# A change to a kernel

A Trainium2 kernel in raw Bass. Each change is traced through the code before it is run; then its result is given, and at the end why.

## The inputs

From the reference program:

~~~python
D_MODEL = 1024
BATCH = 1
SEQ = 4096
DEPTH = 1
POOL_WIDTH = 256
POOL_GROUPS = 4
POOL_WINDOWS = (2, 4, 8, 16)
CONV_WIDTH = 256
CONV_KERNEL = 31
HEAD_DIM = 64
N_Q_HEADS = 8
N_KV_HEADS = 2
Q_PER_KV = N_Q_HEADS // N_KV_HEADS
ATTN_WIDTH = N_Q_HEADS * HEAD_DIM
KV_WIDTH = N_KV_HEADS * HEAD_DIM
WINDOW = 128
BLOCK = 128
D_MIX = POOL_WIDTH + CONV_WIDTH + ATTN_WIDTH
D_IN = 2 * POOL_WIDTH + 3 * CONV_WIDTH + 2 * ATTN_WIDTH + 2 * KV_WIDTH
EPS = 1e-6
kernel_name = "hybrid_pool_conv_swa_block"
_drawn_inputs = setup_inputs
def setup_inputs(seed: int = 0) -> dict:
    key = jax.random.key(seed)
    ks = jax.random.split(key, 14)
    f32 = jnp.float32
    gw = POOL_WIDTH // POOL_GROUPS
    x = jax.random.normal(ks[0], (BATCH, SEQ, D_MODEL), f32)
    ln_g = 1.0 + 0.05 * jax.random.normal(ks[1], (DEPTH, D_MODEL), f32)
    w_in = jax.random.normal(ks[2], (DEPTH, D_MODEL, D_IN), f32) * D_MODEL ** -0.5
    pool_w = jax.random.normal(ks[3], (DEPTH, POOL_GROUPS, gw, gw), f32) * gw ** -0.5
    pool_scale = 0.5 + 0.05 * jax.random.normal(ks[4], (DEPTH, POOL_WIDTH), f32)
    conv_dw = jax.random.normal(ks[5], (DEPTH, CONV_KERNEL, CONV_WIDTH), f32) * CONV_KERNEL ** -0.5
    conv_b = 0.02 * jax.random.normal(ks[6], (DEPTH, CONV_WIDTH), f32)
    conv_ln_g = 1.0 + 0.05 * jax.random.normal(ks[7], (DEPTH, CONV_WIDTH), f32)
    conv_ln_b = 0.02 * jax.random.normal(ks[8], (DEPTH, CONV_WIDTH), f32)
    conv_pw = jax.random.normal(ks[9], (DEPTH, CONV_WIDTH, CONV_WIDTH), f32) * CONV_WIDTH ** -0.5
    attn_sinks = 0.5 * jax.random.normal(ks[10], (DEPTH, N_Q_HEADS), f32)
    w_out = jax.random.normal(ks[11], (DEPTH, D_MIX, D_MODEL), f32) * D_MIX ** -0.5
    final_g = 1.0 + 0.05 * jax.random.normal(ks[12], (D_MODEL,), f32)
    return {"x": x, "ln_g": ln_g, "w_in": w_in, "pool_w": pool_w, "pool_scale": pool_scale,
            "conv_dw": conv_dw, "conv_b": conv_b, "conv_ln_g": conv_ln_g, "conv_ln_b": conv_ln_b,
            "conv_pw": conv_pw, "attn_sinks": attn_sinks, "w_out": w_out, "final_g": final_g}
def setup_inputs(seed=0):
    import zlib
    import numpy as np
    out = dict(_drawn_inputs(seed))
    spreads = {}
    factors = {'ln_g': 2.748,
     'pool_scale': 4.61,
     'conv_b': 8.0,
     'conv_ln_g': 5.353,
     'conv_ln_b': 31.468,
     'attn_sinks': 18.457}
    for name, (base, spread) in spreads.items():
        noise = np.random.default_rng([zlib.crc32(name.encode()), seed]).standard_normal(out[name].shape)
        drawn = base * np.exp(spread * noise) if base else spread * noise
        out[name] = __import__('jax').numpy.asarray(drawn.astype(out[name].dtype))
    for name, factor in factors.items():
        out[name] = (out[name] * factor).astype(out[name].dtype)
    return out
~~~

## The kernel

This version passes the check below. Parts that the changes do not touch are left out, as marked.

~~~python
from contextlib import ExitStack
import concourse.bass as bass
from concourse import mybir
F32 = mybir.dt.float32
F32R = mybir.dt.float32r
ALU = mybir.AluOpType
ACT = mybir.ActivationFunctionType
P = 128
D = 1024
S = 4096
KT = D // P
TB = 512
NB = S // TB
SUB = TB // P
# ... lines 15 to 17 left out
HEADS = 8
KV = 2
GROUP = HEADS // KV
# ... lines 21 to 41 left out
def need(engine, sem, count):
    if not isinstance(count, int) or count > 0:
        engine.wait_ge(sem, count)
class Carrier:
# ... lines 46 to 57 left out
    def dve_wait(self, dve, sem, count):
        dve.wait_ge(sem, count)
        if not isinstance(count, int):
            self.nc.vector.tensor_copy(self.next_cell(), self.cell[:, 0:1])
    def pool_wait(self, pool, sem, count):
        pool.wait_ge(sem, count)
        if not isinstance(count, int):
# ... lines 65 to 70 left out
class XStage:
    def __init__(self, nc, ctx, x, ln_g):
        self.nc, self.x, self.ln_g = nc, x, ln_g
        sb = lambda name, shape, dt=F32: ctx.enter_context(nc.sbuf_tensor(name, shape, dt))
        sem = lambda name: ctx.enter_context(nc.semaphore(name))
# ... lines 76 to 82 left out
        self.hi = sb("xT_hi", [P, KT, TB], F32R)
        self.lo = sb("xT_lo", [P, KT, TB], F32R)
# ... lines 85 to 92 left out
        self.hi_done = sem("xT_hi_done")
        self.lo_done = sem("xT_lo_done")
    def use(self, base, turn, squares):
        self.base, self.turn, self.squares = base, turn, squares
    def load(self, sp, n, block=None):
# ... lines 98 to 106 left out
    def square(self, act, n):
        n = self.base + n
        for s in range(SUB):
            act.wait_ge(self.loaded[s], 16 * n + 16)
            if not isinstance(n, int) or n > 0 or s > 0:
# ... lines 112 to 118 left out
    def scale(self, pool, n, carrier, rows=range(SUB)):
        nc, n = self.nc, self.base + n
        carrier.pool_wait(pool, self.squared, SUB * n + SUB)
        nc.gpsimd.tensor_scalar(self.meansq[:], self.sumsq[:], 1.0 / D, EPS, ALU.mult, ALU.add).then_inc(self.rstd_steps, 1)
# ... lines 123 to 125 left out
        for s in rows:
            nc.gpsimd.tensor_scalar(self.xs[:, s, :], self.xs[:, s, :], self.rstd[:, s:s + 1], 1.0,
                                    ALU.mult, ALU.mult).then_inc(self.scaled, 1)
    def scale_rows(self, dve, n, rows):
        dve.wait_ge(self.rstd_steps, 2 * n + 2)
        for s in rows:
            self.nc.vector.tensor_scalar(self.xs[:, s, :], self.xs[:, s, :], self.rstd[:, s:s + 1], None,
                                         ALU.mult).then_inc(self.scaled, 1)
    def transpose(self, pe, n, k):
        n = self.base + n
        if k == 0:
            pe.wait_ge(self.scaled, SUB * n + SUB)
            if isinstance(n, int) and n == 0:
                pe.wait_ge(self.ident_ready, 2)
        if k >= TURNS:
            pe.wait_ge(self.lo_done, KT * n + k - TURNS + 1)
# ... lines 142 to 145 left out
    def split_hi(self, act, n, k):
        n = self.base + n
        if isinstance(n, int) and n == 0 and k == 0:
            act.wait_ge(self.gain_loaded, 16)
        act.wait_ge(self.turned, KT * n + k + 1)
        self.nc.scalar.activation(self.hi[:, k, :], self.turn[k % TURNS][:], ACT.Copy,
                                  scale=self.gain[:, k:k + 1]).then_inc(self.hi_done, 1)
    def split_lo(self, dve, n, k):
        n = self.base + n
        dve.wait_ge(self.hi_done, KT * n + k + 1)
        self.nc.vector.scalar_tensor_tensor(out=self.lo[:, k, :], in0=self.turn[k % TURNS][:],
                                            scalar=self.gain[:, k:k + 1], in1=self.hi[:, k, :].bitcast(F32),
                                            op0=ALU.mult, op1=ALU.subtract).then_inc(self.lo_done, 1)
def split3(nc, out, w_hi, w_lo, x_hi, x_lo, first, last):
    nc.tensor.matmul(out, w_hi, x_hi, start=first, stop=False)
    nc.tensor.matmul(out, w_lo, x_hi, start=False, stop=False)
    return nc.tensor.matmul(out, w_hi, x_lo, start=False, stop=last)
class Weights:
    def __init__(self, nc, ctx, w_in, w_out):
        self.nc = nc
        self.plan = [(w_in, col, CHUNK, slot) for col, slot in (
            (COL_K, 0), (COL_Q, 1), (COL_Q + CHUNK, 2), (COL_GA, 3), (COL_GA + CHUNK, 4),
            (COL_CB, 1), (COL_CA, 2), (COL_U, 0), (COL_GP, 3), (COL_GC, 4))]
        self.plan += [(w_out, half * TB, TB, half * TB // CHUNK) for half in range(2)]
        self.hi_buf = ctx.enter_context(nc.sbuf_tensor("w_hi", [P, SLOTS, KT * CHUNK], F32R))
        self.lo_buf = ctx.enter_context(nc.sbuf_tensor("w_lo", [P, SLOTS, KT * CHUNK], F32R))
# ... lines 172 to 178 stand in the diff
    def hi(self, c):
        return self.chunk(self.hi_buf, c)
    def lo(self, c):
        return self.chunk(self.lo_buf, c)
    def use(self, landing):
        flat = lambda a: a if len(a.shape) == 2 else a.rearrange("p a b -> p (a b)")
        self.landing = {c: flat(a).rearrange("p (k c) -> p k c", k=KT) for c, a in landing.items()}
    def load(self, sp, c):
        matrix, first, cols, _ = self.plan[c]
        sp.dma_start(self.landing[c], matrix[0, :, first:first + cols].rearrange("(k p) c -> p k c", p=P)
                     ).then_inc(self.loaded[c], 16)
# ... lines 190 to 199 stand in the diff
def attention_phase(nc, st, w, y, y_stored, attn_sinks, y_scratch):
    ctx = ExitStack()
    with ctx:
        sb = lambda name, shape, dt=F32: ctx.enter_context(nc.sbuf_tensor("a_" + name, shape, dt))
        sem = lambda name: ctx.enter_context(nc.semaphore("a_" + name))
        pool_carrier = Carrier(nc, ctx, "a_pool_carrier")
        dve_carrier = Carrier(nc, ctx, "a_dve_carrier")
        bank = lambda name, shape: ctx.enter_context(nc.psum_tensor("a_" + name, shape, F32))
        proj = [bank(f"proj{b}", [P, TB]) for b in range(2)]
# ... lines 209 to 218 left out
        gate = sb("gate", [P, GROUP, TB])
        dist = gate[:, GROUP - 1, 0:2 * P]
        pT = sb("pT", [P, 2, KV, GROUP * P])
        bias = sb("bias", [P, HEADS, 2 * P])
        w.use({CHUNK_K: probs[:, 0], CHUNK_Q: probs[:, 1], CHUNK_Q + 1: y, CHUNK_G: pT.rearrange("p a b c -> p (a b c)"),
               CHUNK_G + 1: probs[:, 0], CHUNK_CB: st.xs[:, 0:2], CHUNK_CA: st.xs[:, 2:4]})
# ... lines 225 to 237 left out
        proj_full = sem("proj_full")
        proj_free = [sem("proj_free0"), sem("proj_free1")]
# ... lines 240 to 252 left out
        den_step = sem("den_step")
        probs_ready = sem("probs_ready")
        p_turned = sem("p_turned")
        pT_act = sem("pT_act")
# ... lines 257 to 262 stand in the diff
        def early(n, p):
            return isinstance(n, int) and n == 0 and p < SLOT["o3"]
        def filled(n, p):
            return USES * n + p + (1 if early(n, p) else 0)
        def earlier(n, p):
            return USES // 2 * n + p // 2 - (0 if p % 2 or early(n, p) else 1)
        def slot(name):
            return SLOT[name]
        halves = [slice(0, HD), slice(HD, P)]
        block = ctx.enter_context(nc.Block())
        @block.sync
        def _(sp):
            st.load(sp, 0)
            w.load(sp, CHUNK_K)
            st.load_gain(sp)
# ... lines 278 to 284 stand in the diff
                sp.dma_start(y_scratch[Y_ATTN:Y_ATTN + GROUP, :, bass.ds(n * TB, TB)].rearrange("t p c -> p t c"),
                             y[:]).then_inc(y_stored, 16)
            st.load(sp, 1)
            with sp.Fori(1, NB - 1) as n:
                st.load(sp, n + 1)
                store(n - 1)
            sp.wait_ge(st.turned, KT * NB)
# ... lines 292 to 298 stand in the diff
        def _(pool):
            carrier = pool_carrier
            carrier.prepare(pool)
            nc.gpsimd.iota(dist[:], pattern=[[-1, 2 * P]], base=P, channel_multiplier=1,
# ... lines 303 to 306 left out
            def alibi(lo, hi, steps):
                for h in range(HEADS):
                    last = nc.gpsimd.tensor_scalar(bias[:, h, lo:hi], dist[:, lo:hi], -(2.0 ** (-8.0 * (h + 1) / HEADS)),
                                                   1.0, ALU.mult, ALU.mult)
                last.then_inc(bias_step, 1)
                pool.wait_ge(bias_step, steps + 1)
                part = bias[:, :, lo:hi]
                nc.gpsimd.affine_select(out=part, in_=part, compare_op=ALU.is_ge, fill=MASKED, base=P - lo,
                                        pattern=[[0, HEADS], [-1, hi - lo]], channel_multiplier=1).then_inc(bias_step, 1)
                pool.wait_ge(bias_step, steps + 2)
                nc.gpsimd.affine_select(out=part, in_=part, compare_op=ALU.is_ge, fill=MASKED, base=WINDOW - 1 - P + lo,
                                        pattern=[[0, HEADS], [1, hi - lo]], channel_multiplier=-1).then_inc(bias_ready, 1)
# ... lines 319 to 321 left out
            def normalise(n, j):
                m, b = 4 * n + j, j % 2
                for kv in range(KV):
                    carrier.pool_wait(pool, den_step, 4 * m + 2 * kv + 2)
                    for t in range(GROUP):
                        h = kv * GROUP + t
                        last = nc.gpsimd.tensor_scalar(probs[:, b, h, :], probs[:, b, h, :], inv[:, b, h:h + 1], 0.5,
                                                       ALU.mult, ALU.mult)
                    last.then_inc(probs_ready, 1)
            def gate_output(n, at):
                pool.wait_ge(proj_free[at[1] % 2], earlier(*at) + 1)
                for t in range(GROUP):
                    last = nc.gpsimd.tensor_tensor(y[:, t, :], y[:, t, :], gate[:, t, :], ALU.mult)
                last.then_inc(gated, 1)
            def body(n):
                if not isinstance(n, int) or n > 0:
                    gate_output(n - 1, (n, slot("o3")))
                if not isinstance(n, int) or n < NB - 1:
                    st.scale(pool, n + 1, carrier)
                if isinstance(n, int) and n == 0:
# ... lines 342 to 351 left out
        def _(act):
            st.square(act, 0)
            w.split_hi(act, CHUNK_K)
            def copy_out(n, p, out):
                act.wait_ge(proj_full, filled(n, p))
                nc.scalar.activation(out, proj[p % 2][:], ACT.Copy).then_inc(proj_free[p % 2], 1)
            def q_hi(n, t):
                p = slot(f"q{t}")
                act.wait_ge(proj_full, filled(n, p))
                for odd in range(2):
                    head = 2 * t + odd
                    last = nc.scalar.activation(q[halves[head // GROUP], head, :], proj[p % 2][halves[odd], :], ACT.Copy,
                                                scale=HD ** -0.5)
                    last.then_inc(q_hi_done, 1)
            def exps(n, j, kv):
                m, b = 4 * n + j, j % 2
                heads = slice(kv * GROUP, (kv + 1) * GROUP)
                act.wait_ge(max_ready, 2 * m + kv + 1)
                nc.scalar.activation(sinkexp[:, b, heads], sinkdiff[:, b, heads], ACT.Exp)
                for t in range(GROUP):
                    h = kv * GROUP + t
# ... lines 373 to 378 left out
            def gate_tanh(n, t):
                p = slot(f"g{t}")
                act.wait_ge(proj_full, filled(n, p))
                nc.scalar.activation(tanh[:, t % 2, :], proj[p % 2][:], ACT.Tanh, scale=0.5).then_inc(tanh_done, 1)
            def body(n):
                first, final = isinstance(n, int) and n == 0, isinstance(n, int) and n == NB - 1
                for kk in range(KT):
# ... lines 386 to 393 stand in the diff
                else:
                    nc.scalar.activation(k_hi[:, :, 0:P], k_hi[:, :, TB:TB + P], ACT.Copy).then_inc(k_halo, 1)
                    act.wait_ge(k_halo, n)
                for kv in range(KV):
                    for rows in halves:
                        last = nc.scalar.activation(k_hi[rows, kv, P:], proj[slot("k") % 2][halves[kv], :], ACT.Copy)
                last.then_inc(k_hi_done, 1)
                if not first:
# ... lines 402 to 407 stand in the diff
                if not final:
                    st.square(act, n + 1)
                q_hi(n, 2)
                if first:
                    w.split_hi(act, CHUNK_G + 1)
                if final:
                    w.split_hi(act, CHUNK_CB)
                q_hi(n, 3)
                if final:
                    w.split_hi(act, CHUNK_CA)
                act.wait_ge(st.squared, SUB * NB if final else SUB * (n + 2))
                copy_out(n, slot("v"), vT)
                act.wait_ge(v_turned, n + 1)
                if not first:
# ... lines 422 to 438 left out
            act.wait_ge(proj_free[slot("g3") % 2], earlier(NB - 1, slot("g3")) + 1)
# ... lines 440 to 443 left out
        def _(dve):
# ... lines 445 to 450 left out
            w.split_lo(dve, CHUNK_K)
            dve.wait_ge(sinks_loaded, 16)
            def take_scores(n, j, kv):
                m, b = 4 * n + j, j % 2
                if isinstance(n, int) and n == 0 and kv == 0:
                    dve.wait_ge(bias_ready, 1 if j == 0 else 2)
                heads = slice(kv * GROUP, (kv + 1) * GROUP)
                carrier.dve_wait(dve, score_full, 2 * m + kv + 1)
                for h in range(kv * GROUP, (kv + 1) * GROUP):
# ... lines 460 to 464 left out
                nc.vector.tensor_scalar(negmax[:, b, heads], rowmax[:, b, heads], -1.0, None, ALU.mult).then_inc(row_step, 1)
                nc.vector.tensor_tensor(sinkdiff[:, b, heads], sinks[:, heads], rowmax[:, b, heads],
                                        ALU.subtract).then_inc(max_ready, 1)
            def invert(m, b, kv):
                heads = slice(kv * GROUP, (kv + 1) * GROUP)
# ... lines 470 to 477 left out
            def make_k_lo(n):
                p = slot("k")
                if not isinstance(n, int) or n > 0:
                    dve.wait_ge(proj_full, filled(n, p))
# ... lines 482 to 484 left out
                for kv in range(KV):
                    last = nc.vector.tensor_tensor(k_lo[halves[kv], P:], proj[p % 2][halves[kv], :],
                                                   k_hi[halves[kv], kv, P:].bitcast(F32), ALU.subtract)
                last.then_inc(proj_free[p % 2], 1)
            def make_q_lo(n, t):
                p = slot(f"q{t}")
                for odd in range(2):
                    head = 2 * t + odd
                    dve.wait_ge(q_hi_done, HEADS * n + head + 1)
                    kv = head // GROUP
                    last = nc.vector.scalar_tensor_tensor(
                        out=q[halves[1 - kv], head, :], in0=proj[p % 2][halves[odd], :], scalar=HD ** -0.5,
                        in1=q[halves[kv], head, :].bitcast(F32), op0=ALU.mult, op1=ALU.subtract)
                last.then_inc(proj_free[p % 2], 1)
            def gate_make(n, t):
                p = slot(f"g{t}")
                if t == 0:
                    need(dve, gated, n)
                dve.wait_ge(tanh_done, GROUP * n + t + 1)
                nc.vector.scalar_tensor_tensor(out=gate[:, t, :], in0=tanh[:, t % 2, :], scalar=1.0, in1=proj[p % 2][:],
                                               op0=ALU.add, op1=ALU.mult).then_inc(proj_free[p % 2], 1)
            def output(n, j, at):
                dve.wait_ge(proj_full, filled(*at))
                if j == 0:
                    need(dve, y_stored, 16 * n)
                nc.vector.tensor_copy(y[:, :, j * P:(j + 1) * P],
                                      proj[at[1] % 2][:].rearrange("p (t c) -> p t c", t=GROUP)).then_inc(proj_free[at[1] % 2], 1)
            def body(n):
                first, final = isinstance(n, int) and n == 0, isinstance(n, int) and n == NB - 1
                for kk in range(KT):
# ... lines 515 to 522 stand in the diff
                    pT_copy(4 * n - 1, 1)
                make_q_lo(n, 0)
# ... lines 525 to 531 stand in the diff
                        w.split_lo(dve, CHUNK_CB + t - 2)
                for j in range(SUB):
                    for kv in range(KV):
                        take_scores(n, j, kv)
# ... lines 536 to 544 left out
                    if j:
                        output(n, j - 1, (n, slot(f"o{j - 1}")))
            body(0)
            with dve.Fori(1, NB - 1) as n:
# ... lines 549 to 558 stand in the diff
                p = slot(name)
                c, half = (CHUNK_K, "kv".index(name)) if name in "kv" else \
                    ((CHUNK_Q if name[0] == "q" else CHUNK_G) + int(name[1]) // 2, int(name[1]) % 2)
# ... lines 562 to 568 stand in the diff
                    last = split3(nc, proj[p % 2][:], w.hi(c)[:, kk, cols], w.lo(c)[:, kk, cols], st.hi[:, kk, :],
                                  st.lo[:, kk, :], kk == 0, kk == KT - 1)
                    if between and kk < KT - 1:
                        between(kk)
                last.then_inc(proj_full, 1)
            def scores(n, j):
                m = 4 * n + j
                keys = slice(j * P, (j + 2) * P)
                for kv in range(KV):
                    need(pe, score_taken, 2 * (m - 1) + kv + 1)
                    rows = halves[kv]
                    for h in range(kv * GROUP, (kv + 1) * GROUP):
# ... lines 581 to 584 left out
            def turn_probs(m, j, kv):
                for kt in range(2):
# ... lines 587 to 589 left out
                    for t in range(GROUP):
                        last = nc.tensor.transpose(st.turn[kt][:, t * P:(t + 1) * P],
                                                   probs[:, j % 2, kv * GROUP + t, kt * P:(kt + 1) * P], st.ident[:])
# ... lines 593 to 595 left out
            def attend(m, j, at):
                p = at[1]
                need(pe, proj_free[p % 2], earlier(*at))
                pe.wait_ge(pT_act, 2 * m + 2)
                pe.wait_ge(pT_dve, 2 * m + 2)
                for kv in range(KV):
                    pairs = slice(kv * GROUP // 2 * P, (kv + 1) * GROUP // 2 * P)
                    for kt in range(2):
                        for odd in range(2):
                            weights = pT[:, kt, kv, :].rearrange("p (t o c) -> p t o c", o=2, c=P)[:, :, odd, :]
                            last = nc.tensor.matmul(proj[p % 2][halves[odd], pairs], v[:, j + kt, halves[kv]], weights,
                                                    start=(kt == 0), stop=(kt == 1))
                last.then_inc(proj_full, 1)
            def body(n):
                first = isinstance(n, int) and n == 0
# ... lines 611 to 613 left out
                if first:
                    project(n, "q0")
                else:
                    project(n, "q0", turning(4 * n - 1, 3, (3, 5)))
                    attend(4 * n - 1, 3, (n, slot("o3")))
                for name in ("q1", "q2", "q3", "v"):
                    project(n, name)
                for name in ("q2", "q3"):
                    pe.wait_ge(proj_free[slot(name) % 2], earlier(n, slot(name)) + 1)
                def turn_v(kk):
                    if kk == 2:
                        pe.wait_ge(proj_free[slot("v") % 2], earlier(n, slot("v")) + 1)
# ... lines 626 to 628 left out
                for j in range(SUB):
# ... lines 630 to 633 left out
                    else:
                        m = 4 * n + j - 1
                        project(n, f"g{j}", turning(m, j - 1, (3, 6) if j == 1 else (0, 3)))
                        attend(m, j - 1, (n, slot(f"o{j - 1}")))
# ... lines 638 to 643 left out
def mixer_phase(nc, st, w, y_out, y_stored, y_conv_stored, y_pool_stored, y_next, y_loaded, pool_w, pool_scale, conv_dw,
                conv_b, conv_ln_g, conv_ln_b, conv_pw, y_scratch):
    ctx = ExitStack()
    with ctx:
        sb = lambda name, shape, dt=F32: ctx.enter_context(nc.sbuf_tensor("m_" + name, shape, dt))
        sem = lambda name: ctx.enter_context(nc.semaphore("m_" + name))
        pool_carrier = Carrier(nc, ctx, "m_pool_carrier")
        dve_carrier = Carrier(nc, ctx, "m_dve_carrier")
        bank = lambda name, shape: ctx.enter_context(nc.psum_tensor("m_" + name, shape, F32))
        proj = [bank(f"proj{b}", [P, TB]) for b in range(2)]
# ... lines 654 to 656 left out
        w.use({CHUNK_U: y_next[:, 0:4], CHUNK_GP: y_next[:, 4:8], CHUNK_GC: y_next[:, 0:4], CHUNK_OUT: y_next,
               CHUNK_OUT + 1: st.xs})
        CHUNK_OF = {"cb": CHUNK_CB, "ca": CHUNK_CA, "u": CHUNK_U, "gp": CHUNK_GP, "gc": CHUNK_GC}
# ... lines 660 to 695 left out
        proj_full = sem("proj_full")
        proj_free = [sem("proj_free0"), sem("proj_free1")]
# ... lines 698 to 712 left out
        SLOT = {name: p for p, name in enumerate(
            ["cb0", "ca0", "cb1", "ca1", "u0", "u1", "pw0", "pw1", "gp0", "gp1", "gc0", "gc1", "po0", "po1"])}
        USES = len(SLOT)
        def early(n, p):
            return isinstance(n, int) and n == 0 and p < SLOT["pw0"]
        def filled(n, p):
            return USES * n + p + 1 - (0 if early(n, p) else 2)
        def earlier(n, p):
            return USES // 2 * n + p // 2 - (0 if early(n, p) else 1)
        block = ctx.enter_context(nc.Block())
        @block.sync
        def _(sp):
            w.load(sp, CHUNK_U)
            w.load(sp, CHUNK_GP)
            with nc.allow_non_contiguous_dma(reason="per-channel constants, once"):
                for i in range(2):
                    cols = slice(i * P, (i + 1) * P)
# ... lines 730 to 735 left out
            for g in range(4):
                half = slice(g % 2 * 64, g % 2 * 64 + 64)
                sp.dma_start(pool_map[half, g // 2, half], pool_w[0, g]).then_inc(small_loaded, 16)
            def store_pool(n):
                sp.wait_ge(y_pool_done, 2 * n + 2)
                sp.dma_start(y_scratch[Y_POOL:Y_POOL + 2, :, bass.ds(n * TB, TB)].rearrange("t p c -> p t c"),
                             y_pool[:]).then_inc(y_pool_stored, 16)
            def store_conv(n):
                sp.wait_ge(y_conv_done, 2 * n + 2)
# ... lines 745 to 751 stand in the diff
                st.load(sp, n + 1)
                store_conv(n - 1)
                store_pool(n)
            w.load(sp, CHUNK_OUT)
            sp.wait_ge(st.turned, KT * 2 * NB)
            w.load(sp, CHUNK_OUT + 1)
# ... lines 758 to 767 stand in the diff
        @block.gpsimd
        def _(pool):
            carrier = pool_carrier
            carrier.prepare(pool)
# ... lines 772 to 776 left out
            def window_sums(n):
                pool.wait_ge(proj_free[0], earlier(n, SLOT["u0"]) + 1)
                pool.wait_ge(proj_free[1], earlier(n, SLOT["u1"]) + 1)
# ... lines 780 to 792 left out
            def window_diffs(n):
                for i in range(2):
                    pool.wait_ge(means_done, 2 * n + i + 1)
                    if isinstance(n, int) and n == 0:
                        nc.gpsimd.tensor_tensor(diff[:, i, 0:HALO], diff[:, i, 0:HALO], widen[:, i, :],
                                                ALU.mult).then_inc(widen_ready, 1)
                        pool.wait_ge(widen_ready, 2 + i)
                    nc.gpsimd.tensor_tensor(diff[:, i, :], diff[:, i, :], u[:, i, HALO:], ALU.subtract).then_inc(diff_done, 1)
            def layer_norm_rstd(n):
                carrier.pool_wait(pool, meanvar_done, SUB * n + SUB)
                nc.gpsimd.tensor_scalar(var_eps[:], meanvar[:, :, 1], EPS, 1.0, ALU.add, ALU.mult).then_inc(rstd_step, 1)
                nc.gpsimd.tensor_scalar(neg_mean[:], meanvar[:, :, 0], -1.0, 1.0, ALU.mult, ALU.mult).then_inc(rstd_step, 1)
# ... lines 805 to 807 left out
                nc.gpsimd.tensor_tensor(ln_shift[:], neg_mean[:], ln_rstd[:], ALU.mult).then_inc(rstd_step, 1)
            def gate_conv(n, at):
                for i in range(2):
                    pool.wait_ge(proj_free[i], earlier(at[0], at[1] + i) + 1)
                    nc.gpsimd.tensor_tensor(y_conv[:, i, :], y_conv[:, i, :], gate_c[:, i, :], ALU.mult).then_inc(y_conv_done, 1)
            def gate_pool(n):
                for i in range(2):
                    pool.wait_ge(proj_free[i], earlier(n, SLOT[f"po{i}"]) + 1)
# ... lines 816 to 830 stand in the diff
                body(n, True)
            body(NB - 1, False)
            layer_norm_rstd(NB - 1)
            gate_conv(NB - 1, (NB, 0))
        @block.scalar
        def _(act):
            def from_proj(n, name, out, func, scale=1.0):
                p = SLOT[name]
                act.wait_ge(proj_full, filled(n, p))
                nc.scalar.activation(out, proj[p % 2][:], func, scale=scale).then_inc(proj_free[p % 2], 1)
# ... lines 841 to 850 left out
            def copy_conv(n, at):
                need(act, y_conv_stored, 16 * n)
                for i in range(2):
                    p = at[1] + i
                    act.wait_ge(proj_full, filled(at[0], p))
                    nc.scalar.activation(y_conv[:, i, :], proj[p % 2][:], ACT.Copy).then_inc(proj_free[p % 2], 1)
            def window_means(n):
                for i in range(2):
                    act.wait_ge(sums_done, 2 * n + i + 1)
                    for g in (2 * i, 2 * i + 1):
                        half = slice(g % 2 * 64, g % 2 * 64 + 64)
                        last = nc.scalar.activation(diff[half, i, :], sums[half, i, g % 2, HALO:], ACT.Copy,
                                                    scale=1.0 / POOL_WINDOWS[g])
                    last.then_inc(means_done, 1)
            def body(n, more):
                first, final = isinstance(n, int) and n == 0, isinstance(n, int) and n == NB - 1
                for kk in range(KT):
                    st.split_hi(act, n, kk)
                from_proj(n, "cb0", sig[:, 0, :], ACT.Tanh, 0.5)
                if first:
                    w.split_hi(act, CHUNK_U)
                if not first:
                    layer_norm_apply(n - 1)
                from_proj(n, "cb1", sig[:, 1, :], ACT.Tanh, 0.5)
                if first:
# ... lines 876 to 881 stand in the diff
                if first:
                    act.wait_ge(halo_zero, 2)
                else:
                    act.wait_ge(diff_done, 2 * n)
                    nc.scalar.activation(u[:, :, 0:HALO], u[:, :, TB:], ACT.Copy).then_inc(u_halo, 1)
# ... lines 887 to 894 stand in the diff
                    copy_conv(n - 1, (n, SLOT["pw0"]))
                    act.wait_ge(y_pool_done, 2 * n)
                from_proj(n, "gp0", gate_p[:, 0, :], ACT.Silu)
                window_means(n)
                from_proj(n, "gp1", gate_p[:, 1, :], ACT.Silu)
                if final:
                    w.split_hi(act, CHUNK_OUT + 1)
                if not first:
# ... lines 903 to 905 left out
                if first:
# ... lines 907 to 910 left out
                for i in range(2):
                    p = SLOT[f"po{i}"]
                    act.wait_ge(proj_full, filled(n, p))
                    nc.scalar.activation(y_pool[:, i, :], proj[p % 2][:], ACT.Copy).then_inc(proj_free[p % 2], 1)
# ... lines 915 to 922 left out
        def _(dve):
# ... lines 924 to 928 left out
            def prepare_constants():
                dve.wait_ge(small_loaded, SMALL)
                nc.vector.tensor_scalar(taps[:], taps[:], 0.5, None, ALU.mult).then_inc(taps_ready, 1)
                nc.vector.tensor_tensor(pool_lhs[:], pool_map[:], pscale[:], ALU.mult).then_inc(pool_lhs_ready, 1)
                dve.wait_ge(count_step, 2)
                for g, window in enumerate(POOL_WINDOWS):
                    half = slice(g % 2 * 64, g % 2 * 64 + 64)
                    nc.vector.tensor_scalar(count[half, g // 2, :], count[half, g // 2, :], 1.0 / window, 1.0, ALU.mult,
# ... lines 937 to 940 left out
            def glu(n, i):
                p = SLOT[f"ca{i}"]
                if not (isinstance(n, int) and n == 0):
# ... lines 944 to 947 left out
                dve.wait_ge(proj_free[b % 2], earlier(n, b) + 1)
                dve.wait_ge(proj_full, filled(n, p))
                nc.vector.scalar_tensor_tensor(out=h[:, i, PAD:], in0=sig[:, i, :], scalar=1.0, in1=proj[p % 2][:],
                                               op0=ALU.add, op1=ALU.mult).then_inc(proj_free[p % 2], 1)
            def tap(n, i, j):
                if j == 0:
                    p = SLOT[f"ca{i}"]
                    dve.wait_ge(proj_free[p % 2], earlier(n, p) + 1)
                    need(dve, conv_turned, 2 * n)
                    nc.vector.tensor_scalar(conv[:, i, :], h[:, i, 0:TB], taps[:, i, 0:1], conv_bias[:, i:i + 1],
                                            ALU.mult, ALU.add).then_inc(tap_done[i], 1)
                else:
                    dve.wait_ge(tap_done[i], TAPS * n + j)
                    nc.vector.scalar_tensor_tensor(out=conv[:, i, :], in0=h[:, i, j:j + TB], scalar=taps[:, i, j:j + 1],
                                                   in1=conv[:, i, :], op0=ALU.mult, op1=ALU.add).then_inc(tap_done[i], 1)
# ... lines 963 to 969 left out
            LEAD = 12
            ORDER = [(0, j) for j in range(LEAD)]
            for j in range(LEAD, TAPS):
                ORDER += [(0, j), (1, j - LEAD)]
            ORDER += [(1, j) for j in range(TAPS - LEAD, TAPS)]
            def some_taps(n, lo, hi):
                for i, j in ORDER[lo:hi]:
                    tap(n, i, j)
            def body(n):
                first = isinstance(n, int) and n == 0
                for kk in range(KT):
                    st.split_lo(dve, n, kk)
                if not first:
# ... lines 983 to 1002 stand in the diff
        def _(pe):
            def project(n, name, between=None):
                p, c = SLOT[name], CHUNK_OF[name[:-1]]
# ... lines 1006 to 1012 stand in the diff
                    last = split3(nc, proj[p % 2][:], w.hi(c)[:, kk, cols], w.lo(c)[:, kk, cols], st.hi[:, kk, :],
                                  st.lo[:, kk, :], kk == 0, kk == KT - 1)
                    if between:
                        between(kk)
                last.then_inc(proj_full, 1)
            def turn_conv(n):
                for i in range(2):
                    pe.wait_ge(tap_done[i], TAPS * n + TAPS)
                for b in range(2):
                    for s in (2 * b, 2 * b + 1):
                        for i in range(2):
                            last = nc.tensor.transpose(tok[b][:, s % 2, i * P:(i + 1) * P],
                                                       conv[:, i, s * P:(s + 1) * P], st.ident[:])
                    last.then_inc(conv_turned, 1)
# ... lines 1027 to 1032 left out
            def pointwise(n, at):
                pe.wait_ge(hs_done, 2 * n + 2)
                for o in range(2):
                    p = at[1] + o
                    need(pe, proj_free[p % 2], earlier(at[0], p))
                    for i in range(2):
                        last = nc.tensor.matmul(proj[p % 2][:], pw[:, i, o * P:(o + 1) * P], hs[:, i, :],
                                                start=(i == 0), stop=(i == 1))
                    last.then_inc(proj_full, 1)
            def map_pool(n):
                pe.wait_ge(diff_done, 2 * n + 2)
                if isinstance(n, int) and n == 0:
                    pe.wait_ge(pool_lhs_ready, 1)
                for i in range(2):
                    p = SLOT[f"po{i}"]
                    need(pe, proj_free[p % 2], earlier(n, p))
                    nc.tensor.matmul(proj[p % 2][:], pool_lhs[:, i, :], diff[:, i, :], start=True, stop=True).then_inc(proj_full, 1)
            def body(n):
                first = isinstance(n, int) and n == 0
                for kk in range(TURNS):
                    st.transpose(pe, n, kk)
                if not first:
                    turn_conv(n - 1)
# ... lines 1056 to 1059 left out
                if not first:
                    turn_z(n - 1)
                project(n, "u0")
                project(n, "u1")
                if first:
                    pe.wait_ge(small_loaded, SMALL)
# ... lines 1066 to 1074 stand in the diff
                body(n)
            body(NB - 1)
            turn_z(NB - 1)
            pointwise(NB - 1, (NB, 0))
def output_phase(nc, st, w, y_out, y, y_loaded, y_conv_stored, y_pool_stored, x, final_g, y_scratch, out):
    ctx = ExitStack()
    with ctx:
        sb = lambda name, shape, dt=F32: ctx.enter_context(nc.sbuf_tensor("o_" + name, shape, dt))
        sem = lambda name: ctx.enter_context(nc.semaphore("o_" + name))
        pool_carrier = Carrier(nc, ctx, "o_pool_carrier")
        y_hi = [sb("y_hi", [P, KT, TB], F32R), st.hi]
        y_lo = [sb("y_lo", [P, KT, TB], F32R), st.lo]
# ... lines 1087 to 1132 left out
        def _(pool):
# ... lines 1134 to 1137 left out
            def body(n, b):
                for s in range(SUB):
                    col = slice(s, s + 1)
                    carrier.pool_wait(pool, squared, SUB * n + s + 1)
                    nc.gpsimd.tensor_scalar(meansq[:, b, col], sumsq[:, b, col], 1.0 / D, EPS, ALU.mult,
# ... lines 1143 to 1149 left out
        def _(act):
# ... lines 1151 to 1160 left out
            def body(n, b, more):
                for s in range(SUB):
# ... lines 1163 to 1166 left out
                    if not isinstance(n, int) or n > 0 or s > 0:
# ... lines 1168 to 1170 left out
                if more > 1:
                    if isinstance(n, int) and n == NB - 3:
# ... lines 1173 to 1184 left out
        def _(dve):
            def split(n, b, k):
                dve.wait_ge(y_hi_done, KT * n + k + 1)
                nc.vector.tensor_tensor(y_lo[b][:, k, :], y[:, k, :], y_hi[b][:, k, :].bitcast(F32),
                                        ALU.subtract).then_inc(y_lo_done, 1)
# ... lines 1190 to 1194 left out
            def finish(n, b, s):
                dve.wait_ge(rstd_step, 2 * SUB * n + 2 * s + 2)
                if not isinstance(n, int) or n > 0 or s >= 2:
                    dve.wait_ge(stored[s % 2], 16 * 2 * n + 16 * (s // 2))
                nc.vector.scalar_tensor_tensor(out=res[:, s % 2, :], in0=xs[b][:, s, :], scalar=rstd[:, b, s:s + 1],
                                               in1=gain[:], op0=ALU.mult, op1=ALU.mult).then_inc(finished, 1)
            def body(n, b, more, uses):
                if uses is not None:
                    dve.wait_ge(x_loaded[b], uses)
                for s in range(SUB):
# ... lines 1205 to 1209 left out
                    for half in range(2):
                        cols = slice(half * TB, (half + 1) * TB)
                        dve.wait_ge(acc_full, 8 * n + 2 * s + half + 1)
                        nc.vector.tensor_tensor(xs[b][:, s, cols], acc[s % 2 * 2 + half][:], xs[b][:, s, cols],
# ... lines 1214 to 1223 left out
        def _(pe):
            def body(n, b):
                for s in range(SUB):
                    toks = slice(s * P, (s + 1) * P)
# ... lines 1228 to 1234 stand in the diff
                        for k in range(KT):
                            if s == 0 and half == 0:
                                pe.wait_ge(y_lo_done, KT * n + k + 1)
                            last = split3(nc, acc[bank][:], y_hi[b][:, k, toks], y_lo[b][:, k, toks],
# ... lines 1239 to 1250 left out
        sem = lambda name: ctx.enter_context(nc.semaphore(name))
# ... lines 1252 to 1278 left out
~~~

## The check

Each version is built for the chip and then run in the instruction-level simulator with its race detector on. The run must end, and the outputs must be finite and agree with the reference within bounds. A version can fail by a data race, a semaphore race, a deadlock, NaN or inf, wrong values, a read of memory that it has not written, or a refusal by the build. The simulator fills memory that was never written with NaN and refuses most reads of bytes that still belong to an earlier tile.

## Change 1, to the kernel above

~~~diff
--- before.py
+++ after.py
@@ -172,7 +172,7 @@
         sem = lambda name: ctx.enter_context(nc.semaphore(name))
         self.loaded = [sem(f"w_loaded{c}") for c in range(len(self.plan))]
         self.hi_done = sem("w_hi_done")
-        self.lo_done = sem("w_lo_done")
+        self.lo_done = [sem(f"w_lo_done{c}") for c in range(len(self.plan))]
     def chunk(self, buf, c):
         _, _, cols, slot = self.plan[c]
         return buf[:, slot:slot + cols // CHUNK].rearrange("p s c -> p (s c)").rearrange("p (k c) -> p k c", k=KT)
@@ -190,10 +190,14 @@
     def split_hi(self, act, c):
         act.wait_ge(self.loaded[c], 16)
         self.nc.scalar.activation(self.hi(c), self.landing[c], ACT.Copy).then_inc(self.hi_done, 1)
+    def split_lo_on_pool(self, pool, c):
+        pool.wait_ge(self.hi_done, c + 1)
+        self.nc.gpsimd.tensor_tensor(self.lo(c), self.landing[c], self.hi(c).bitcast(F32),
+                                     ALU.subtract).then_inc(self.lo_done[c], 1)
     def split_lo(self, dve, c):
         dve.wait_ge(self.hi_done, c + 1)
         self.nc.vector.tensor_tensor(self.lo(c), self.landing[c], self.hi(c).bitcast(F32),
-                                     ALU.subtract).then_inc(self.lo_done, 1)
+                                     ALU.subtract).then_inc(self.lo_done[c], 1)
 CHUNK_K, CHUNK_Q, CHUNK_G = 0, 1, 3
 CHUNK_CB, CHUNK_CA, CHUNK_U, CHUNK_GP, CHUNK_GC = 5, 6, 7, 8, 9
 CHUNK_OUT = 10
@@ -257,6 +261,7 @@
         pT_dve = sem("pT_dve")
         tanh_done = sem("tanh_done")
         gated = sem("gated")
+        tail_gated = sem("tail_gated")
         SLOT = {name: p for p, name in enumerate(
             ["k", "q0", "o3", "q1", "q2", "q3", "v", "g0", "g1", "o0", "g2", "o1", "g3", "o2"])}
         USES = len(SLOT)
@@ -278,7 +283,7 @@
             sp.dma_start(sinks[:], attn_sinks[0:1, :].to_broadcast([P, HEADS])).then_inc(sinks_loaded, 16)
             for c in range(CHUNK_Q, CHUNK_CB):
                 if c == CHUNK_G + 1:
-                    sp.wait_ge(w.lo_done, CHUNK_K + 1)
+                    sp.wait_ge(w.lo_done[CHUNK_K], 1)
                 w.load(sp, c)
             def store(n):
                 sp.wait_ge(gated, n + 1)
@@ -292,7 +297,7 @@
             w.load(sp, CHUNK_CB)
             w.load(sp, CHUNK_CA)
             store(NB - 2)
-            sp.wait_ge(w.lo_done, CHUNK_CA + 1)
+            sp.wait_ge(w.lo_done[CHUNK_CA], 1)
             st.load(sp, NB, 0)
             store(NB - 1)
         @block.gpsimd
@@ -386,8 +391,6 @@
                     st.split_hi(act, n, kk)
                     if first and kk == 3:
                         w.split_hi(act, CHUNK_Q)
-                if first:
-                    w.split_hi(act, CHUNK_Q + 1)
                 act.wait_ge(proj_full, filled(n, slot("k")))
                 if first:
                     act.wait_ge(halo_zero, 3)
@@ -402,6 +405,8 @@
                     pT_copy(4 * n - 1, 0)
                     pT_copy(4 * n - 1, 1)
                 q_hi(n, 0)
+                if first:
+                    w.split_hi(act, CHUNK_Q + 1)
                 q_hi(n, 1)
                 if first:
                     w.split_hi(act, CHUNK_G)
@@ -515,8 +520,6 @@
                     st.split_lo(dve, n, kk)
                     if first and kk == 3:
                         w.split_lo(dve, CHUNK_Q)
-                if first:
-                    w.split_lo(dve, CHUNK_Q + 1)
                 make_k_lo(n)
                 if not first:
                     pT_copy(4 * n - 1, 0)
@@ -525,7 +528,7 @@
                 if not first:
                     output(n - 1, 3, (n, slot("o3")))
                 for t in range(1, GROUP):
-                    if first and t > 1:
+                    if first:
                         w.split_lo(dve, CHUNK_Q + t)
                     make_q_lo(n, t)
                     if final and t >= 2:
@@ -549,10 +552,15 @@
                 body(n)
             body(NB - 1)
             pT_copy(4 * NB - 1, 0)
+            done, last = slice(0, (SUB - 1) * P), slice((SUB - 1) * P, TB)
+            for name in ("g3", "o2"):
+                dve.wait_ge(proj_free[slot(name) % 2], earlier(NB - 1, slot(name)) + 1)
+            nc.vector.tensor_tensor(y[:, :, done], y[:, :, done], gate[:, :, done], ALU.mult).then_inc(tail_gated, 1)
             pT_copy(4 * NB - 1, 1)
-            output(NB - 1, 3, (NB, 0))
-            dve.wait_ge(proj_free[0], earlier(NB, 0) + 1)
-            nc.vector.tensor_tensor(y[:], y[:], gate[:], ALU.mult).then_inc(gated, 1)
+            dve.wait_ge(proj_full, filled(NB, 0))
+            dve.wait_ge(tail_gated, 1)
+            nc.vector.tensor_tensor(y[:, :, last], proj[0][:].rearrange("p (t c) -> p t c", t=GROUP), gate[:, :, last],
+                                    ALU.mult).then_inc(gated, 1)
         @block.tensor
         def _(pe):
             def project(n, name, between=None):
@@ -562,7 +570,7 @@
                 cols = slice(half * P, (half + 1) * P)
                 need(pe, proj_free[p % 2], earlier(n, p))
                 if isinstance(n, int) and n == 0:
-                    pe.wait_ge(w.lo_done, c + 1)
+                    pe.wait_ge(w.lo_done[c], 1)
                 for kk in range(KT):
                     if name == "k":
                         pe.wait_ge(st.lo_done, st.lo_count(n, kk))
@@ -745,7 +753,7 @@
                 sp.dma_start(y_scratch[Y_CONV:Y_CONV + 2, :, bass.ds(n * TB, TB)].rearrange("t p c -> p t c"),
                              y_conv[:]).then_inc(y_conv_stored, 16)
             st.load(sp, 1)
-            sp.wait_ge(w.lo_done, CHUNK_U + 1)
+            sp.wait_ge(w.lo_done[CHUNK_U], 1)
             w.load(sp, CHUNK_GC)
             store_pool(0)
             with sp.Fori(1, NB - 1) as n:
@@ -758,10 +766,10 @@
             store_conv(NB - 2)
             for stored, count in ((y_stored, 16 * NB), (y_pool_stored, 16), (y_conv_stored, 16)):
                 sp.wait_ge(stored, count)
-            sp.wait_ge(w.lo_done, CHUNK_OUT + 1)
+            sp.wait_ge(w.lo_done[CHUNK_OUT], 1)
             sp.dma_start(y_next[:], y_scratch[:, :, 0:TB].rearrange("t p c -> p t c")).then_inc(y_loaded, 16)
             store_pool(NB - 1)
-            sp.wait_ge(w.lo_done, CHUNK_OUT + 2)
+            sp.wait_ge(w.lo_done[CHUNK_OUT + 1], 1)
             st.load(sp, NB, 0)
             store_conv(NB - 1)
         SMALL = 16 * (2 * 4 + 1 + 1 + 4)
@@ -816,15 +824,21 @@
                     nc.gpsimd.tensor_tensor(y_pool[:, i, :], y_pool[:, i, :], gate_p[:, i, :], ALU.mult).then_inc(y_pool_done, 1)
             def body(n, more):
                 if isinstance(n, int) and n == 0:
+                    for c in (CHUNK_U, CHUNK_GP):
+                        w.split_lo_on_pool(pool, c)
                     pool.wait_ge(widen_ready, 1)
                 else:
                     layer_norm_rstd(n - 1)
                 if more:
                     st.scale(pool, n + 1, carrier)
+                if isinstance(n, int) and n == 0:
+                    w.split_lo_on_pool(pool, CHUNK_GC)
                 window_sums(n)
                 if not isinstance(n, int) or n > 0:
                     gate_conv(n - 1, (n, SLOT["pw0"]))
                 window_diffs(n)
+                if isinstance(n, int) and n == NB - 1:
+                    w.split_lo_on_pool(pool, CHUNK_OUT)
                 gate_pool(n)
             body(0, True)
             with pool.Fori(1, NB - 1) as n:
@@ -876,6 +890,8 @@
                     w.split_hi(act, CHUNK_GP)
                 if more:
                     st.square(act, n + 1)
+                if first:
+                    w.split_hi(act, CHUNK_GC)
                 if not first:
                     norm_silu(n - 1)
                 act.wait_ge(proj_full, filled(n, SLOT["u0"]))
@@ -887,8 +903,6 @@
                     act.wait_ge(u_halo, n)
                 for i in range(2):
                     from_proj(n, f"u{i}", u[:, i, HALO:], ACT.Copy)
-                if first:
-                    w.split_hi(act, CHUNK_GC)
                 if final:
                     w.split_hi(act, CHUNK_OUT)
                 if not first:
@@ -983,20 +997,13 @@
                     layer_norm_stats(n - 1)
                 glu(n, 0)
                 if first:
-                    w.split_lo(dve, CHUNK_U)
                     prepare_constants()
                 some_taps(n, 0, LEAD)
                 glu(n, 1)
-                if first:
-                    w.split_lo(dve, CHUNK_GP)
-                some_taps(n, LEAD, 2 * LEAD)
-                if first:
-                    w.split_lo(dve, CHUNK_GC)
-                some_taps(n, 2 * LEAD, len(ORDER))
+                some_taps(n, LEAD, len(ORDER))
             body(0)
             with dve.Fori(1, NB) as n:
                 body(n)
-            w.split_lo(dve, CHUNK_OUT)
             layer_norm_stats(NB - 1)
             w.split_lo(dve, CHUNK_OUT + 1)
         @block.tensor
@@ -1006,7 +1013,7 @@
                 cols = slice(int(name[-1]) * P, int(name[-1]) * P + P)
                 need(pe, proj_free[p % 2], earlier(n, p))
                 if isinstance(n, int) and n == 0:
-                    pe.wait_ge(w.lo_done, c + 1)
+                    pe.wait_ge(w.lo_done[c], 1)
                 for kk in range(KT):
                     if name == "cb0":
                         pe.wait_ge(st.lo_done, st.lo_count(n, kk))
@@ -1066,9 +1073,9 @@
                 else:
                     pointwise(n - 1, (n, SLOT["pw0"]))
                 for name in ("gp0", "gp1", "gc0", "gc1"):
-                    if isinstance(n, int) and n == NB - 1 and name == "gc1":
-                        turn_conv(n)
                     project(n, name)
+                if isinstance(n, int) and n == NB - 1:
+                    turn_conv(n)
                 map_pool(n)
             body(0)
             with pe.Fori(1, NB - 1) as n:
@@ -1228,7 +1235,7 @@
                     for half in range(2):
                         w_hi, w_lo = w.hi(CHUNK_OUT + half), w.lo(CHUNK_OUT + half)
                         if isinstance(n, int) and n == 0 and s == 0:
-                            pe.wait_ge(w.lo_done, CHUNK_OUT + half + 1)
+                            pe.wait_ge(w.lo_done[CHUNK_OUT + half], 1)
                         bank = s % 2 * 2 + half
                         if not isinstance(n, int) or n > 0 or s >= 2:
                             pe.wait_ge(added, 8 * n + 2 * s + half - 3)
~~~

### Trace

1. Hunks in order.
- Weights: `lo_done` becomes twelve semaphores `w_lo_done{c}`, and `split_lo_on_pool` is new.
- Attention semaphores: `tail_gated` is new.
- Attention sync: two waits become per chunk.
- Attention scalar: `split_hi(CHUNK_Q + 1)` moves after `q_hi(n, 0)`.
- Attention vector: `split_lo(CHUNK_Q + 1)` moves into the `t` loop at t=1.
- Attention tail: the last `output` and the whole-`y` multiply become two partial multiplies.
- Attention tensor: the `project` wait becomes per chunk.
- Mixer sync: three waits become per chunk.
- Mixer pool: splits of U, GP, GC and OUT arrive.
- Mixer scalar: `split_hi(CHUNK_GC)` moves up.
- Mixer vector: four splits leave.
- Mixer tensor: the wait becomes per chunk, and the last `turn_conv` moves after gc1.
- Output tensor: the wait becomes per chunk.

2. `hi_done` is still one counter, and `wait_ge(self.hi_done, c + 1)` is right only if the scalar engine splits in chunk order. The printed order is K, Q (kk==3), Q+1 after `q_hi(n,0)`, G after `q_hi(n,1)`, G+1 after `q_hi(n,2)`, CB, CA; then U, GP, GC, OUT, OUT+1. That is 0 to 11, so the c-th split lifts it to c+1, and only that engine increments it. The counts hold.

3. Does each `lo_done[c]` get exactly one increment? Vector: K, Q (kk==3), t=1..3 with `CHUNK_Q + t` = 2, 3, 4, CB and CA at `CHUNK_CB + t - 2`, and OUT+1. Pool: U, GP, GC, OUT. All twelve are covered once. Every printed reader now indexes, so no wait is handed a list. Thirteen more semaphores are likely to fit, though the full total is not printed.

4. Does moving Q+1 make a cycle at n=0?
- Tensor: k, then q0 (c=1, `lo_done[1]` set at kk==3). q1 is slot 3 with earlier(0,3)=1, so it needs q0 freed. q2 needs `lo_done[2]`.
- Scalar: `q_hi(0,0)` needs proj_full 2, then splits Q+1, then `q_hi(0,1)`.
- Vector: `make_q_lo(0,0)` frees q0, then `split_lo(2)` waits hi_done 3, then `make_q_lo(0,1)`.
- hi_done 3 needs only q0 and the DMA, so q1, then q2, can go. G at t=2 needs hi_done 4, reached after q1; G+1 needs 5, reached after q2.

There is no ring.

5. Chunk Q+1 lands in `y`. Could `y` be overwritten before the later split reads it? The first writer is `output(0, 0, ...)` on the same vector queue, several waits later. It waits for proj_full of o0, and the tensor engine got there past q2's `pe.wait_ge(w.lo_done[c], 1)`. That closes the write after read through a semaphore. The scalar read precedes through hi_done.

6. Attention tail. NB=8, USES=14. g3 is slot 12: earlier(7,12)+1 = 49+6-1+1 = 55 on proj_free[0]. Even slots give 6 at n=0 (no o3) and 7 for each of seven more, 55 in all. o2 is slot 13: 49+6+1 = 56 on proj_free[1], with 7×8 = 56 uses. Both waits therefore need every increment so far, so all gates g0 to g3 and outputs o0 to o2 have completed before the multiply. The Trainium skill's VectorE page says the drain alone does not make a same-engine read after write safe; here the semaphores do it.

7. The tail's second half. filled(8,0) = 112; uses are 13+14×7 = 111, plus the last attend, 112. The multiply reads `proj[0]` viewed as [128,4,128], `gate[:, :, 384:512]`, and writes `y` columns 384 to 511. It has one PSUM input and one SBUF input, which the skill's PSUM page allows ("at most one tensor input from PSUM"). `tail_gated` ≥ 1 precedes it, so `gated`, reaching 8, covers both halves for `store(NB - 1)`. Pool supplied the first 7, and `gate_make` at n=7 already waited for gated 7, so the eighth is ordered.

8. The removed `output(NB-1, 3, (NB, 0))` also carried an increment of proj_free[0] to 56. Who waited for it? Only the removed `earlier(NB, 0) + 1`. The scalar tail waits 55, and the last attend needs earlier(8,0)=55. Nothing printed is starved. Its y_stored wait applied only at j == 0, so none is lost: output(7,0) waited 112.

9. Mixer pool at n=0. U waits hi_done 8 and GP 9. Scalar reaches GP after cb0 and cb1, which depend on tensor, CB and CA, not on pool. `count` work in lines 772 to 776 precedes `body`; those lines are not shown in full. Then `widen_ready` needs the vector's `prepare_constants`, which depends on `small_loaded` and `count_step`.

10. GC: pool first does `st.scale(1)`, needing `st.square(act, 1)`, which the scalar issues before `split_hi(GC)`. That split needs loaded[GC]; sync loads it after `lo_done[CHUNK_U]`, which pool gave at its start. No wait points back at pool's GC step. GC's landing reuses `y_next[:, 0:4]`: lo_done[U] follows pool's read, and pool followed the scalar's read through hi_done. Does the DMA of OUT into `y_next` follow pool's reads of GP and GC? The tensor engine waits lo_done for both, then po runs, `gate_pool` waits proj_free, and `store_pool(0)` waits y_pool_done. It is ordered.

11. Pool operands: `tensor_tensor` subtract with both inputs and output in SBUF, landing F32, `hi` bitcast F32, output F32R. GpSimd may use SBUF, and the shapes match the vector form. The Trainium skill does not say that GpSimd cannot write this dtype; this stays a small risk.

12. OUT covers slots 0 and 1 (U, CB). Scalar splits hi after u0 and u1 of n=7, so tensor reads of both slots are finished, MATMULs completing in order; pool's write to `lo` follows hi_done 11. Cycle check: scalar splits OUT before `window_means(7)`; pool passes `window_diffs(7)` and finds hi_done 11; loaded[OUT] needs only `store_pool(6)` and `store_conv(5)`. Sync's reuse of `y_next` waits lo_done[OUT], and of `st.xs` waits lo_done[OUT+1]. The vector's OUT+1 waits 12, from the scalar after gp1. All progress.

13. `turn_conv(7)` after gc1 waits tap_done 31×8 per half. The taps need glu and earlier conv_turned only, not po. So `map_pool` is not blocked for ever. Writing `tok` later cannot introduce an earlier overwrite; scalar's left-out lines 915 to 922 are not shown. The pre-tail `layer_norm_stats(7)` follows conv_turned.

14. Weighing: no count, order or operand was found broken. The riskiest new access is the split multiply of `y`, closed by the 55 and 56 waits and `dve.wait_ge(tail_gated, 1)`. The residual risks are the F32R write on pool and unseen lines. The forecast is that it passes.

Verdict before the run: it passes the check (chance of passing: 84 in 100).

### Result

The version passed the check.

## Why change 1 passed

A near version failed with a semaphore race:

~~~text
SemaphoreRace: DVE (I-3778) increments semaphore 126:w_lo_done from 11 to 12 and is not ordered after SP (I-2811)'s wait for it >= 11, which can be met by Pool (I-2994) (incremented it to 11) and also by this update: on hardware the wait may pass after either.
~~~

From that version to this one (the hunks that bear on the fault; 6 others are left out):

~~~diff
--- before.py
+++ after.py
@@ -173,5 +173,5 @@
         self.loaded = [sem(f"w_loaded{c}") for c in range(len(self.plan))]
         self.hi_done = sem("w_hi_done")
-        self.lo_done = sem("w_lo_done")
+        self.lo_done = [sem(f"w_lo_done{c}") for c in range(len(self.plan))]
     def chunk(self, buf, c):
         _, _, cols, slot = self.plan[c]
@@ -194,9 +194,9 @@
         pool.wait_ge(self.hi_done, c + 1)
         self.nc.gpsimd.tensor_tensor(self.lo(c), self.landing[c], self.hi(c).bitcast(F32),
-                                     ALU.subtract).then_inc(self.lo_done, 1)
+                                     ALU.subtract).then_inc(self.lo_done[c], 1)
     def split_lo(self, dve, c):
         dve.wait_ge(self.hi_done, c + 1)
         self.nc.vector.tensor_tensor(self.lo(c), self.landing[c], self.hi(c).bitcast(F32),
-                                     ALU.subtract).then_inc(self.lo_done, 1)
+                                     ALU.subtract).then_inc(self.lo_done[c], 1)
 CHUNK_K, CHUNK_Q, CHUNK_G = 0, 1, 3
 CHUNK_CB, CHUNK_CA, CHUNK_U, CHUNK_GP, CHUNK_GC = 5, 6, 7, 8, 9
@@ -754,5 +754,5 @@
                              y_conv[:]).then_inc(y_conv_stored, 16)
             st.load(sp, 1)
-            sp.wait_ge(w.lo_done, CHUNK_U + 1)
+            sp.wait_ge(w.lo_done[CHUNK_U], 1)
             w.load(sp, CHUNK_GC)
             store_pool(0)
~~~

The change splits the work behind `lo_done` between two engines: Pool now makes the low halves of U, GP, GC and OUT through `split_lo_on_pool`, while the vector engine keeps K, Q, Q+1, G, G+1, CB, CA and OUT+1. A single counter cannot tell who raised it, so the place most easily broken is a wait on a count.

The near version kept that counter. Its message names SP's wait for >= 11, met by Pool's increment to 11, and a DVE increment from 11 to 12 that is not ordered after that wait. Counting chunks, 11 is `CHUNK_OUT + 1`, so the wait is likely `sp.wait_ge(w.lo_done, CHUNK_OUT + 1)`, the Pool increment OUT's split, and the DVE one `w.split_lo(dve, CHUNK_OUT + 1)`. That split waits only for `hi_done` 12, which the scalar engine gives; nothing printed makes it come after SP's wait or after Pool's OUT split.

The line that holds is `self.lo_done = [sem(f"w_lo_done{c}") for c in range(len(self.plan))]`: each semaphore has one increment by one engine, and each wait asks for 1. The rule is that an update ordered neither after a wait nor after the increments that the wait counted must not also be able to meet it. `hi_done` may stay shared, since only the scalar engine raises it, in chunk order.

On a chip. No chip run of this version is shown, and a pass in the simulator leaves that open.

The trace in hindsight. The forecast was right. Step 3 decided it: one increment per `lo_done[c]` and every printed reader indexed; step 2 explains why `hi_done` may stay a single counter. Step 3 counts writers without stating the hazard of two engines on one counter, which the near run shows.

Step 3 also has a false number: "Thirteen more semaphores". `lo_done` grows from one to twelve, eleven more, and `tail_gated` makes twelve more.

The pass settles, for the checker, step 11's doubt over Pool writing F32R and step 3's semaphore total. Steps 9 and 13 rested partly on left-out lines.

To carry over. When work whose completions raise one counting semaphore is divided between engines, check for each wait whether another engine's increment, ordered neither after that wait nor after the increments that it counts, could also meet it; one semaphore per item removes the question.
